# A change to a kernel

A Trainium2 kernel in Tile for eight cores. Each change is traced through the code before it is run; then its result is given, and at the end why.

## The reference

~~~python
import jax, jax.numpy as jnp
from jax import lax
import numpy as np
D_MODEL = 1024
BATCH = 1
SEQ = 256
DEPTH = 2
MLSTM_HEADS = 4
MLSTM_HEAD_DIM = D_MODEL // MLSTM_HEADS
MLSTM_WIDTH = MLSTM_HEADS * MLSTM_HEAD_DIM
MLSTM_CHUNK = 64
QK_CONV_WIDTH = 4
CONV_WIDTH = D_MODEL
SHORT_CONV_K = 3
D_FF = 3584
N_EXPERTS = 8
TOP_K = 2
N_DENSE = (DEPTH + 1) // 2
N_MOE = DEPTH // 2
ALPHA = (2 * DEPTH) ** 0.25
BETA = (8 * DEPTH) ** -0.25
LN_EPS = 1e-5
SPLIT_SIZES = (2 * MLSTM_WIDTH, MLSTM_WIDTH, MLSTM_WIDTH, MLSTM_HEADS, MLSTM_HEADS,
               CONV_WIDTH, CONV_WIDTH, CONV_WIDTH, D_MODEL, D_MODEL)
PROJ_WIDTH = sum(SPLIT_SIZES)
kernel_name = 'hybrid_mlstm_shortconv_moe_deepnorm'
def _split_points():
    pts, acc = [], 0
    for s in SPLIT_SIZES[:-1]:
        acc += s
        pts.append(acc)
    return pts
def layer_norm(x, g, b):
    xf = x.astype(jnp.float32)
    mu = xf.mean(-1, keepdims=True)
    var = jnp.square(xf - mu).mean(-1, keepdims=True)
    y = (xf - mu) * lax.rsqrt(var + LN_EPS) * g.astype(jnp.float32) + b.astype(jnp.float32)
    return y.astype(x.dtype)
def causal_depthwise_conv(u, w):
    K = w.shape[0]
    return lax.conv_general_dilated(
        u, w[:, None, :].astype(u.dtype), window_strides=(1,), padding=[(K - 1, 0)],
        dimension_numbers=('NWC', 'WIO', 'NWC'), feature_group_count=u.shape[-1])
def mlstm_chunkwise(q, k, v, i_pre, f_pre):
    Bsz, H, S, d = q.shape
    L = MLSTM_CHUNK
    nc = S // L
    f32 = jnp.float32
    lf = jax.nn.log_sigmoid(f_pre.astype(f32))
    li = i_pre.astype(f32)
    def chunks(t):
        t = t.astype(f32).reshape((Bsz, H, nc, L) + t.shape[3:])
        return jnp.moveaxis(t, 2, 0)
    qc, kc, vc, lic = chunks(q), chunks(k), chunks(v), chunks(li)
    bc = jnp.cumsum(chunks(lf), axis=-1)
    mask = jnp.tril(jnp.ones((L, L), dtype=bool))
    def step(carry, xs):
        C, n, m = carry
        qj, kj, vj, bj, lij = xs
        a = bj + m[..., None]
        Dm = bj[..., :, None] - bj[..., None, :] + lij[..., None, :]
        Dm = jnp.where(mask, Dm, -jnp.inf)
        mt = jnp.maximum(a, Dm.max(-1))
        W = jnp.exp(Dm - mt[..., None])
        scores = jnp.einsum('bhtk,bhsk->bhts', qj, kj) * W
        inter = jnp.exp(a - mt)
        num = jnp.einsum('bhts,bhsv->bhtv', scores, vj) \
            + inter[..., None] * jnp.einsum('bhtk,bhkv->bhtv', qj, C)
        den = scores.sum(-1) + inter * jnp.einsum('bhtk,bhk->bht', qj, n)
        h = num / jnp.maximum(jnp.abs(den), jnp.exp(-mt))[..., None]
        bL = bj[..., -1]
        g = bL[..., None] - bj + lij
        m_new = jnp.maximum(bL + m, g.max(-1))
        decay = jnp.exp(bL + m - m_new)
        ws = jnp.exp(g - m_new[..., None])
        kw = kj * ws[..., None]
        C_new = decay[..., None, None] * C + jnp.einsum('bhsk,bhsv->bhkv', kw, vj)
        n_new = decay[..., None] * n + kw.sum(-2)
        return (C_new, n_new, m_new), h
    init = (jnp.zeros((Bsz, H, d, d), f32), jnp.zeros((Bsz, H, d), f32), jnp.zeros((Bsz, H), f32))
    _, hs = lax.scan(step, init, (qc, kc, vc, bc, lic))
    return jnp.moveaxis(hs, 0, 2).reshape(Bsz, H, S, d)
def token_mixer(h, w_in, b_gates, conv_qk, hn_gain, conv_short, w_out):
    Bsz, S, _ = h.shape
    H, Dh, W = MLSTM_HEADS, MLSTM_HEAD_DIM, MLSTM_WIDTH
    p = h @ w_in
    qk, v, o, ig, fg, cb, cc, cx, ga, gb = jnp.split(p, _split_points(), axis=-1)
    qk = jax.nn.silu(causal_depthwise_conv(qk, conv_qk))
    q, k = jnp.split(qk, 2, axis=-1)
    heads = lambda t: t.reshape(Bsz, S, H, Dh).transpose(0, 2, 1, 3)
    i_pre = (ig + b_gates[:H]).transpose(0, 2, 1)
    f_pre = (fg + b_gates[H:]).transpose(0, 2, 1)
    hm = mlstm_chunkwise(heads(q), heads(k) * (Dh ** -0.5), heads(v), i_pre, f_pre)
    hm = hm.transpose(0, 2, 1, 3)
    mu = hm.mean(-1, keepdims=True)
    var = jnp.square(hm - mu).mean(-1, keepdims=True)
    hm = (hm - mu) * lax.rsqrt(var + LN_EPS) * hn_gain.reshape(H, Dh).astype(jnp.float32)
    y_a = jax.nn.sigmoid(o) * hm.reshape(Bsz, S, W).astype(h.dtype)
    y_b = cb * causal_depthwise_conv(cc * cx, conv_short)
    merged = jax.nn.sigmoid(ga) * y_a + jax.nn.sigmoid(gb) * y_b
    return merged @ w_out
def swiglu(h, w13, w2):
    a, b = jnp.split(h @ w13, 2, axis=-1)
    return (jax.nn.silu(a) * b) @ w2
def moe_ffn(h, w_router, w13, w2):
    Bsz, S, D = h.shape
    t = h.reshape(Bsz * S, D)
    logits = (t @ w_router).astype(jnp.float32)
    top_v, top_i = lax.top_k(logits, TOP_K)
    probs = jax.nn.softmax(top_v, axis=-1)
    gates = (jax.nn.one_hot(top_i, N_EXPERTS, dtype=jnp.float32) * probs[..., None]).sum(-2)
    out = jnp.zeros_like(t)
    for e in range(N_EXPERTS):
        out = out + gates[:, e, None].astype(t.dtype) * swiglu(t, w13[e], w2[e])
    return out.reshape(Bsz, S, D)
def setup_float32(seed: int = 0) -> dict:
    key = jax.random.key(0)
    ks = jax.random.split(key, 20)
    f32 = jnp.float32
    nrm = lambda k, shape, scale: jax.random.normal(k, shape, f32) * scale
    D, H, W, Wc = D_MODEL, MLSTM_HEADS, MLSTM_WIDTH, CONV_WIDTH
    b_gates = jnp.concatenate(
        [nrm(ks[5], (DEPTH, H), 0.1),
         jnp.linspace(3.0, 6.0, H, dtype=f32)[None, :] + nrm(ks[6], (DEPTH, H), 0.1)], axis=-1)
    return {
        'x': nrm(ks[0], (BATCH, SEQ, D), 1.0),
        'c': nrm(ks[1], (BATCH, D), 1.0),
        'w_ada': nrm(ks[2], (DEPTH, D, 6 * D), 0.5 * D ** -0.5),
        'b_ada': nrm(ks[3], (DEPTH, 6 * D), 0.02),
        'w_in': nrm(ks[4], (DEPTH, D, PROJ_WIDTH), D ** -0.5),
        'b_gates': b_gates,
        'conv_qk': nrm(ks[7], (DEPTH, QK_CONV_WIDTH, 2 * W), QK_CONV_WIDTH ** -0.5),
        'hn_gain': 1.0 + nrm(ks[8], (DEPTH, W), 0.05),
        'conv_short': nrm(ks[9], (DEPTH, SHORT_CONV_K, Wc), SHORT_CONV_K ** -0.5),
        'w_out': nrm(ks[10], (DEPTH, D, D), BETA * D ** -0.5),
        'ln_g': 1.0 + nrm(ks[11], (DEPTH, 2, D), 0.05),
        'ln_b': nrm(ks[12], (DEPTH, 2, D), 0.02),
        'dense_w13': nrm(ks[13], (N_DENSE, D, 2 * D_FF), D ** -0.5),
        'dense_w2': nrm(ks[14], (N_DENSE, D_FF, D), BETA * D_FF ** -0.5),
        'w_router': nrm(ks[15], (N_MOE, D, N_EXPERTS), D ** -0.5),
        'moe_w13': nrm(ks[16], (N_MOE, N_EXPERTS, D, 2 * D_FF), D ** -0.5),
        'moe_w2': nrm(ks[17], (N_MOE, N_EXPERTS, D_FF, D), BETA * D_FF ** -0.5),
    }
def reference_float32(x, c, w_ada, b_ada, w_in, b_gates, conv_qk, hn_gain, conv_short, w_out,
              ln_g, ln_b, dense_w13, dense_w2, w_router, moe_w13, moe_w2):
    cond = jax.nn.silu(c)
    for l in range(DEPTH):
        mod = (cond @ w_ada[l] + b_ada[l])[:, None, :]
        sh_a, sc_a, g_a, sh_f, sc_f, g_f = jnp.split(mod, 6, axis=-1)
        h = x * (1 + sc_a) + sh_a
        y = token_mixer(h, w_in[l], b_gates[l], conv_qk[l], hn_gain[l], conv_short[l], w_out[l])
        x = layer_norm(ALPHA * x + (1 + g_a) * y, ln_g[l, 0], ln_b[l, 0])
        h = x * (1 + sc_f) + sh_f
        if l % 2 == 0:
            y = swiglu(h, dense_w13[l // 2], dense_w2[l // 2])
        else:
            y = moe_ffn(h, w_router[l // 2], moe_w13[l // 2], moe_w2[l // 2])
        x = layer_norm(ALPHA * x + (1 + g_f) * y, ln_g[l, 1], ln_b[l, 1])
    return x
_drawn_inputs = setup_float32
def setup_float32(seed=0):
    import zlib
    import numpy as np
    out = dict(_drawn_inputs(seed))
    spreads = {}
    factors = {'hn_gain': 3.098}
    for name, (base, spread) in spreads.items():
        noise = np.random.default_rng([zlib.crc32(name.encode()), seed]).standard_normal(out[name].shape)
        drawn = base * np.exp(spread * noise) if base else spread * noise
        out[name] = __import__('jax').numpy.asarray(drawn.astype(out[name].dtype))
    for name, factor in factors.items():
        out[name] = (out[name] * factor).astype(out[name].dtype)
    return out
def setup_inputs():
    return {k: jnp.asarray(v).astype(jnp.bfloat16) for k, v in setup_float32(0).items()}
def reference(**inputs):
    out = reference_float32(**{k: v.astype(jnp.float32) for k, v in inputs.items()})
    return jax.tree.map(lambda v: v.astype(jnp.bfloat16), out)
~~~

## The kernel

This version passes the check below. Parts that the changes do not touch are left out, as marked.

~~~python
import numpy as np
import ml_dtypes
from concourse import mybir
import concourse.bass as bass
AF = mybir.ActivationFunctionType
ALU = mybir.AluOpType
BF = mybir.dt.bfloat16
F32 = mybir.dt.float32
I32 = mybir.dt.int32
G8 = [list(range(8))]
ALPHA = 4.0 ** 0.25
EPS = 1e-5
ALL = ("core_a", "core_b", "hbm")
SYNC = mybir.DependencyInfo(mybir.DependencyClass.Sync, mybir.DependencyReason.DATA)
def input_shard_spec():
    return {
        "hn_gain": (None, ALL),
        "conv_short": (None, None, ALL),
        "w_out": (None, ALL, None),
        "dense_w2": (None, ALL, None),
        "moe_w13": (None, "hbm", None, None),
        "moe_w2": (None, "hbm", ("core_a", "core_b"), None),
    }
def kernel(tc, ins, outs):
    nc = tc.nc
    V, S, T, P, Y = nc.vector, nc.scalar, nc.tensor, nc.gpsimd, nc.sync
# ... lines 27 to 33 left out
    io = np.tile(np.arange(1, 257, dtype=np.float32), (128, 1))
    cst_d = nc.inline_tensor(np.concatenate([eye, tri, io], 1).astype(ml_dtypes.bfloat16), name="cst_tab")
    with tc.sbuf_pool(name="wp", bufs=8) as wp, tc.sbuf_pool(name="cp", bufs=1) as cp, \
            tc.sbuf_pool(name="ap", bufs=1) as ap, \
            tc.psum_pool(name="ps", bufs=4) as ps, tc.psum_pool(name="pb", bufs=4) as pb:
        def W(shape):
            return wp.tile(shape, BF, tag="W", name="wt")
        def PS(shape, dt=F32):
            return ps.tile(shape, dt, tag="ps", name="pst")
        def PB(shape, dt=F32):
            return pb.tile(shape, dt, tag="pb", name="pbt")
        def ld(o, i, after=None):
            d = tc.keep_in_program_order(Y.dma_start(o, i))
            for ev in (after if isinstance(after, tuple) else (after,)):
                if ev is not None:
                    tc.add_manual_dep(d.ins, ev.ins.name, SYNC, reason="pace loads")
            return d
        bc = lambda c: c.unsqueeze(2).to_broadcast([128, 8, 32])
        tb = lambda c: c.unsqueeze(1).to_broadcast([128, 8, 32])
        kt = lambda t: t.rearrange("p (k t) -> p k t", k=8)
        rowsA = cp.tile([16, 128], BF, name="rowsA")
        cst = cp.tile([128, 512], BF, name="cst")
# ... lines 56 to 58 left out
        keep = tc.keep_in_program_order
        def act(*a, **k):
            return keep(S.activation(*a, **k))
        def acopy(o, i):
            return keep(S.copy(o, i))
        def preload(n):
            return keep(S.preload_act_table_set(n))
        preload("silu_and_others")
        rows = cp.tile([128, 128], BF, name="rows")
        wz = ap.tile([128, 256], BF, tag="qk3", name="wz")
        V.memset(wz[:], 0.0)
        def warm(n, rhs, w):
            po = PS([128, 256])
            for _ in range(n):
                T.matmul(po[:], w, rhs, start=True, stop=True)
        warm(20, wz[:], wz[:, 0:128])
        adaA = [None, None]
        adaB = [None, None]
        def load_ada(l, part, after=None):
            v = ins["w_ada"][l].rearrange("(k p) f -> p k f", p=128)
            if part == 0:
                adaA[l] = W([128, 8, 256])
                return ld(adaA[l][:], v[:, :, bass.ds(pid * 256, 256)], after)
            adaB[l] = W([128, 8, 512])
            return ld(adaB[l][:], v[:, :, bass.ds(pid * 512 + 2048, 512)], after)
        load_ada(0, 0)
        ld(rowsA[8:10, :], ins["b_ada"][0, bass.ds(pid * 256, 256)].rearrange("(m p) -> m p", p=128))
        xtok = ap.tile([128, 2, 1024], BF, tag="he0", name="xtok")
        ld(xtok[:], ins["x"][0].rearrange("(a p) d -> p a d", p=128))
        xown = ap.tile([32, 1024], BF, tag="yt2", name="xown")
        ld(xown[:], ins["x"][0, bass.ds(pid * 32, 32), :])
        bgs = cp.tile([128, 16], BF, name="bgs")
        ld(bgs[:], ins["b_gates"].rearrange("l g -> (l g)").partition_broadcast(128))
        cqk = cp.tile([8, 2, 256], BF, name="cqk")
        P.dma_start(cqk[:], ins["conv_qk"].rearrange("l t (j x) -> (l t) j x", j=2)[:, :, bass.ds(hd * 256, 256)])
        P.dma_start(rows[74:80, :], ins["conv_short"].rearrange("l j c -> (l j) c"))
        P.dma_start(rows[80:82, :], ins["hn_gain"][:, :])
        P.dma_start(rows[66:70, :], ins["b_ada"][0, bass.ds(pid * 512 + 2048, 512)].rearrange("(m p) -> m p", p=128))
        P.dma_start(rows[64:66, :], ins["b_ada"][1, bass.ds(pid * 256, 256)].rearrange("(m p) -> m p", p=128))
        P.dma_start(rows[70:74, :], ins["b_ada"][1, bass.ds(pid * 512 + 2048, 512)].rearrange("(m p) -> m p", p=128))
        Y.dma_start(rows[0:32, :], ins["ln_g"].rearrange("l j (k p) -> (l j k) p", p=128))
        Y.dma_start(rows[32:64, :], ins["ln_b"].rearrange("l j (k p) -> (l j k) p", p=128))
        ones = cp.tile([128, 128], BF, name="ones")
        P.memset(ones[:], 1.0)
        onesD = cp.tile([128, 128], BF, name="onesD")
        P.memset(onesD[:], 1.0 / 1024)
        onesH = cp.tile([128, 128], BF, name="onesH")
        P.memset(onesH[:], 1.0 / 256)
        onef = cp.tile([128, 256], F32, name="onef")
        P.memset(onef[:], 1.0)
        epst = cp.tile([128, 1], F32, name="epst")
        P.memset(epst[:], EPS)
        lnet = cp.tile([128, 1], F32, name="lnet")
        P.memset(lnet[:], float(np.log(EPS)))
        mixw = [{}, {}]
        def mix_g(l):
            w = mixw[l]
            w["g"] = cp.tile([128, 8, 8], BF, name="wg%d" % l)
            with nc.allow_non_contiguous_dma(reason="gate columns"):
                return ld(w["g"][:], ins["w_in"][l].rearrange("(k p) f -> p k f", p=128)[:, :, 4096:4104])
        def mix_qkv(l, s, after=None):
            w = mixw[l]
            if "qk" not in w:
                w["qk"] = W([128, 8, 768])
            ld(w["qk"][:, :, 256 * s:256 * s + 256],
               ins["w_in"][l].rearrange("(k p) f -> p k f", p=128)[:, :, bass.ds(hd * 256 + 1024 * s, 256)], after)
        def mix_r(l, s, after=None):
            w = mixw[l]
            if "r" not in w:
                w["r"] = W([128, 8, 768])
            off = (5128, 6152, 4104, 3072, 7176, 8200)[s]
            ld(w["r"][:, :, 128 * s:128 * s + 128],
               ins["w_in"][l].rearrange("(k p) f -> p k f", p=128)[:, :, bass.ds(pid * 128 + off, 128)], after)
        def mix_o(l):
            mixw[l]["o"] = ap.tile([128, 1024], BF, tag="yt3", name="wo")
            ld(mixw[l]["o"][:], ins["w_out"][l])
        dw = {}
        def load_d13(h, after=None):
            if h == 0:
                dw["13"] = W([128, 8, 896])
            w13v = ins["dense_w13"][0].rearrange("(k p) f -> p k f", p=128)
            for b in range(2):
                ld(dw["13"][:, 4 * h:4 * h + 4, 448 * b:448 * b + 448], w13v[:, 4 * h:4 * h + 4, bass.ds(pid * 448 + 3584 * b, 448)], after if b == 0 else None)
        def load_d2(h, after=None):
            if h == 0:
                dw["2"] = W([112, 4, 1024])
            ld(dw["2"][:, 2 * h:2 * h + 2], ins["dense_w2"][0].rearrange("(k p) f -> p k f", p=112)[:, 2 * h:2 * h + 2], after)
        m13 = ins["moe_w13"][0].rearrange("e (k p) f -> e p k f", p=128)
        m2 = ins["moe_w2"][0].rearrange("e (k p) f -> e p k f", p=128)
        mw = {}
        def load_moe(i, h, after=None):
            e, j = divmod(i, 3)
            if h == 0:
                mw[e, j] = W([128, 8, 896] if j < 2 else [128, 7, 1024])
            t = mw[e, j]
            if j < 2:
                ld(t[:, 4 * h:4 * h + 4, :], m13[e, :, 4 * h:4 * h + 4, bass.ds(qt * 896 + 3584 * j, 896)], after)
            elif h == 0:
                ld(t[:, 0:4, :], m2[e, :, 0:4], after)
            else:
                ld(t[:, 4:7, :], m2[e, :, 4:7], after)
        ptA = PS([128, 16], BF)
        T.transpose(ptA[:, 0:10], rowsA[0:10, :], ident[0:10, 0:10])
        cond = cp.tile([128, 8], BF, name="cond")
        act(cond[:], ptA[:, 0:8], AF.Silu)
        bA0 = cp.tile([128, 2], F32, name="bA0")
        V.tensor_copy(bA0[:], ptA[:, 8:10])
        preload("natural_log_exp_and_others")
        def allgather(o, i):
            with tc.collective(replica_groups=G8, shared_outs=[o], sems=1) as cc:
                inc = cc.remote_dma_broadcast_einops(o, i, remote_sem=cc.sems[0], repeat="R p f -> S p R f")
                cc.wait_inc(cc.sems[0], inc, acquire=[o])
        def gemv(w, n, bias, mo):
            pm = PS([128, 8])
            for m in range(n):
                for k in range(8):
                    T.matmul(pm[:, m:m + 1], w[:, k, 128 * m:128 * m + 128], cond[:, k:k + 1], start=(k == 0), stop=(k == 7))
            return V.tensor_add(mo, pm[:, 0:n], bias)
        moA0 = cp.tile([128, 2], F32, name="moA0")
        ev = gemv(adaA[0], 2, bA0[:], moA0[:])
        mgA0 = cp.tile([128, 8, 2], F32, name="mgA0")
# ... lines 180 to 206 left out
        def plus1(l, s):
            t = cp.tile([128, 8], F32, name="os%d%d" % (l, s))
            V.tensor_scalar_add(t[:], secs[l, s], 1.0)
            return t
        pq = PS([128, 2, 16], BF)
        for m in range(2):
            for j in range(2):
                T.transpose(pq[:, m, 8 * j:8 * j + 8], cqk[:, j, 128 * m:128 * m + 128], ident[0:8, 0:8])
        warm(24, wz[:], wz[:, 0:128])
        cqT = cp.tile([128, 2, 16], F32, name="cqT")
        keep(V.tensor_copy(cqT[:], pq[:]))
        bg = cp.tile([128, 4], F32, name="bg")
        keep(V.tensor_copy(bg[:], bgs[:].rearrange("p (g h) -> p g h", h=4)[:, :, bass.ds(hd, 1)].rearrange("p g h -> p (g h)")))
        wgo = [None, None]
        dgs = [None, None]
        def prep_gate(l):
            wgo[l] = cp.tile([128, 8, 2], BF, name="wgo%d" % l)
            keep(V.tensor_copy(wgo[l][:], mixw[l]["g"][:].rearrange("p k (j h) -> p k j h", h=4)[:, :, :, bass.ds(hd, 1)].rearrange("p k j h -> p k (j h)")))
        def prep_conv(l, g):
            if g == 0:
                dgs[l] = ap.tile([128, 19, 128], BF, tag="he1", name="dg")
            for m in range(2):
                for j in range(4):
                    c = 8 * g + 4 * l + j
                    keep(V.tensor_scalar_mul(dgs[l][:, m * 8 + 4 * g + j, :], ident, cqT[:, m, c:c + 1]))
        def prep_short(l):
            for j in range(3):
                keep(V.tensor_scalar_mul(dgs[l][:, 16 + j, :], ident, csh[:, 3 * l + j:3 * l + j + 1]))
        prep_conv(0, 0)
        prep_gate(0)
        os_ = {(0, 1): plus1(0, 1)}
        h0 = ap.tile([128, 8, 256], BF, tag="hc", name="h0")
        for k in range(8):
            xp = xps[k // 4][:, k % 4, :]
            if k % 8 in (0, 1, 3, 4, 6):
                V.tensor_scalar(h0[:, k, :], xp, os_[0, 1][:, k:k + 1], secs[0, 0][:, k:k + 1], ALU.mult, ALU.add)
            else:
                act(h0[:, k, :], xp, AF.Identity, bias=secs[0, 0][:, k:k + 1], scale=os_[0, 1][:, k:k + 1])
        pt = PS([128, 128], BF)
        T.transpose(pt[:, 0:82], rows[0:82, :], ident[0:82, 0:82])
        prm = cp.tile([128, 82], F32, name="prm")
        keep(V.tensor_copy(prm[:], pt[:, 0:82]))
        csh = cp.tile([128, 6], F32, name="csh")
        keep(V.tensor_scalar_mul(csh[:], prm[:, 74:80], 0.5))
        hng = cp.tile([128, 2], F32, name="hng")
        keep(V.tensor_scalar_mul(hng[:], prm[:, 80:82], 0.25))
        prep_conv(0, 1)
        prep_short(0)
        ax = [cp.tile([128, 256], BF, name="axh"), cp.tile([128, 256], BF, name="axl")]
        def split_residual(f):
            P.tensor_copy(ax[0][:], f)
            P.tensor_sub(ax[1][:], f, ax[0][:])
        xo = PS([128, 8, 32], BF)
        for k in range(8):
            T.transpose(xo[:, k, :], xown[:, 128 * k:128 * k + 128], ident[0:32, 0:32])
        xrf = cp.tile([128, 256], F32, name="xrf")
        V.tensor_scalar_mul(xrf[:], xo[:].rearrange("p k t -> p (k t)"), ALPHA)
        split_residual(xrf[:])
        def mixer(l, hr, hs, mid=None):
            w = mixw[l]
            wqk, wr, dg = w["qk"], w["r"], dgs[l]
            gps = []
            for j in range(2):
                g = PS([128, 256])
                for k in range(8):
                    T.matmul(g[:], wgo[l][:, k, 1 - j:2 - j].to_broadcast([128, 128]), hr(k), start=(k == 0), stop=(k == 7))
                gs = ap.tile([128, 256], F32, tag="gs%d" % j, name="gs")
                act(gs[:], g[:], AF.Identity, bias=bg[:, 2 * l + 1 - j:2 * l + 2 - j])
                gps.append(gs)
            fg, ig = gps
            def proj(wt, c0, m):
                pj = (PS if m % 2 else PB)([128, 256])
                for k in range(8):
                    T.matmul(pj[:], wt[:, k, c0 + 128 * m:c0 + 128 * m + 128], hr(k), start=(k == 0), stop=(k == 7))
                return pj
            na = ap.tile([128, 256], F32, tag="g0", name="na")
            V.scalar_tensor_tensor(na[:], fg[:], -1.0, fg[:], ALU.mult, ALU.min)
            act(na[:], na[:], AF.Exp)
            act(na[:], na[:], AF.Ln, bias=1.0)
            lf = ap.tile([128, 256], F32, tag="g1", name="lf")
            V.scalar_tensor_tensor(lf[:], fg[:], 0.0, na[:], ALU.min, ALU.subtract)
            Bc = ap.tile([128, 256], F32, tag="g2", name="Bc")
            V.tensor_tensor_scan(Bc[:], onef[:], lf[:], 0.0, ALU.mult, ALU.add)
            rr = ap.tile([128, 256], F32, tag="g3", name="rr")
            V.tensor_sub(rr[:], ig[:], Bc[:])
            Mc = ap.tile([128, 256], F32, tag="g4", name="Mc")
            V.tensor_tensor_scan(Mc[:], rr[:], rr[:], 0.0, ALU.max, ALU.max)
            rcol = ap.tile([128, 2], F32, tag="g5", name="rcol")
            junk = ap.tile([128, 128], F32, tag="th0", name="junk")
            for a in range(2):
                V.tensor_tensor_reduce(junk[:], rr[:, 128 * a:128 * a + 128], ident, 1.0, 0.0, ALU.mult, ALU.add, rcol[:, a:a + 1])
            us = []
            for t in range(4):
                pj = proj(wqk, 0, t)
                u = ap.tile([128, 259], BF, tag="u%d" % t, name="u")
                V.memset(u[:, 0:3], 0.0)
                V.tensor_copy(u[:, 3:259], pj[:])
                us.append(u)
            wm = []
            for a in range(2):
                n = 256 - 128 * a
                t = ap.tile([128, n], F32, tag="wm%d" % a, name="wm")
# ... lines 309 to 312 left out
            em = ap.tile([128, 256], F32, tag="g7", name="em")
# ... lines 314 to 318 left out
            for t in range(4):
# ... lines 320 to 322 left out
                s = ap.tile([128, 256], BF, tag="qk%d" % t, name="qk")
# ... lines 324 to 326 left out
            for a in range(2):
# ... lines 328 to 330 left out
                vs = ap.tile([128, 1], F32, tag="vs%d" % a, name="vs")
                vt = ap.tile([128, 256], F32, tag="vt%d" % a, name="vt")
                act(vt[:], pv[:], AF.Copy, accum_out=vs[:])
                V.tensor_scalar_mul(vs[:], vs[:], 1.0 / 256)
                v = ap.tile([128, 256], BF, tag="vc%d" % a, name="vc")
# ... lines 336 to 338 left out
            for a in range(2):
# ... lines 340 to 343 left out
                p = ap.tile([128, n], BF, tag="pT%d" % a, name="pT")
# ... lines 345 to 347 left out
            for s in range(3):
                po = proj(wr, 0, 3 + s)
                t = ap.tile([128, 256], BF, tag="th%d" % s, name="th")
# ... lines 351 to 355 left out
            gg = ap.tile([128, 256], BF, tag="gg", name="gg")
# ... lines 357 to 359 left out
            den = PS([128, 256])
            T.matmul(den[:], ones[:], pT[0][:], start=True, stop=False)
            T.matmul(den[:, 128:256], ones[:], pT[1][:], start=False, stop=True)
            nm = PB([128, 2, 256])
            for m, c0 in enumerate((eg * 128, (1 - eg) * 128)):
                T.matmul(nm[:, m, :], vc[0][:, bass.ds(c0, 128)], pT[0][:], start=True, stop=False)
                T.matmul(nm[:, m, 128:256], vc[1][:, bass.ds(c0, 128)], pT[1][:], start=False, stop=True)
            den2 = ap.tile([128, 256], F32, tag="den2", name="den2")
            act(den2[:], den[:], AF.Square)
            sq = ap.tile([128, 2, 256], BF, tag="sq", name="sq")
            act(sq[:], nm[:], AF.Square)
            dnb = ap.tile([128, 256], BF, tag="dnb", name="dnb")
            V.scalar_tensor_tensor(dnb[:], den2[:], EPS, em[:], ALU.mult, ALU.max)
            ya = ap.tile([128, 256], F32, tag="ya", name="ya")
            V.scalar_tensor_tensor(ya[:], nm[:, 0, :], hng[:, l:l + 1], gg[:], ALU.mult, ALU.mult)
            pcc = proj(wr, 0, 0)
            ms = PS([128, 256])
            T.matmul(ms[:], ident, dnb[:], start=True, stop=False)
            for m in range(2):
                T.matmul(ms[:], onesH[:], sq[:, m, :], start=False, stop=(m == 1))
            ccs = ap.tile([128, 256], BF, tag="ccs", name="ccs")
            acopy(ccs[:], pcc[:])
            rs = ap.tile([128, 256], F32, tag="rs", name="rs")
            act(rs[:], ms[:], AF.Ln)
            act(rs[:], rs[:], AF.Exp, scale=-0.5)
            pcx = proj(wr, 0, 1)
            uu = ap.tile([128, 258], BF, tag="uu", name="uu")
            V.memset(uu[:, 0:2], 0.0)
            V.tensor_mul(uu[:, 2:258], pcx[:], ccs[:])
            V.tensor_mul(ya[:], ya[:], rs[:])
            pcb = proj(wr, 0, 2)
            cbs = ap.tile([128, 256], BF, tag="cbs", name="cbs")
# ... lines 392 to 395 left out
            yb = ap.tile([128, 256], BF, tag="yb", name="yb")
            V.tensor_mul(yb[:], pu[:], cbs[:])
            mg = ap.tile([128, 256], BF, tag="mg", name="mg")
            V.tensor_add(mg[:], ya[:], yb[:])
            return mg
        def exchange(part, scale):
            yss, rvs = [], []
            pz = PB([128, 256])
            T.matmul(pz[:], ident, ax[0][:], start=True, stop=False)
            last = None
            for hf in range(2):
                ys = ap.tile([128, 8, 4, 32], BF, tag="ys%d" % hf, name="ys")
# ... lines 408 to 415 left out
                        last_s = act(dst, src, AF.Copy, scale=scale[:, d:d + 1])
                yss.append(ys)
                rvs.append(ap.tile([128, 8, 128], BF, tag="rv%d" % hf, name="rv"))
            warm(8, yss[0][:, 0:2].rearrange("p j k t -> p (j k t)"), ones[:])
            with tc.collective(replica_groups=G8, shared_outs=[r[:] for r in rvs], sems=2) as cc:
                for hf in range(2):
                    inc = cc.remote_dma_broadcast_einops(rvs[hf][:], yss[hf][:].rearrange("p j k t -> p j (k t)"), remote_sem=cc.sems[hf], rearrange="R p S f -> S p R f")
                    cc.wait_inc(cc.sems[hf], inc, acquire=[rvs[hf][:]])
            for hf in range(2):
                for r in range(8):
                    T.matmul(pz[:, 128 * hf:128 * hf + 128], ident, rvs[hf][:, r, :], start=False, stop=False)
            T.matmul(pz[:], ident, ax[1][:], start=False, stop=True)
            return pz, (last, last_s)
        def layer_norm(pz, A, B):
            zb = ap.tile([128, 256], BF, tag="zb", name="zb")
            zq = ap.tile([128, 256], BF, tag="zq", name="zq")
            V.tensor_copy(zb[:], pz[:])
            act(zq[:], pz[:], AF.Square)
            st = PS([128, 2, 32])
            for k in range(8):
                T.matmul(st[:, 0, :], onesD[:], zb[:, 32 * k:32 * k + 32], start=(k == 0), stop=(k == 7))
            for k in range(8):
                T.matmul(st[:, 1, :], onesD[:], zq[:, 32 * k:32 * k + 32], start=(k == 0), stop=(k == 7))
            mu = ap.tile([128, 32], F32, tag="mu", name="mu")
            keep(V.tensor_copy(mu[:], st[:, 0, :]))
            mu2 = ap.tile([128, 32], F32, tag="mu2", name="mu2")
            keep(V.tensor_mul(mu2[:], mu[:], mu[:]))
            vr = ap.tile([128, 32], F32, tag="vr", name="vr")
            keep(V.tensor_sub(vr[:], st[:, 1, :], mu2[:]))
            keep(V.tensor_scalar_max(vr[:], vr[:], 0.0))
            rs = ap.tile([128, 32], F32, tag="lnrs", name="lnrs")
            act(rs[:], vr[:], AF.Ln, bias=epst[:])
            act(rs[:], rs[:], AF.Exp, scale=-0.5)
            zc = ap.tile([128, 8, 32], F32, tag="zc", name="zc")
            keep(V.tensor_sub(zc[:], kt(pz[:]), tb(mu[:])))
            zA = ap.tile([128, 8, 32], F32, tag="zA", name="zA")
            keep(V.tensor_mul(zA[:], zc[:], bc(A)))
            warm(14, zq[:], ones[:])
            hb = ap.tile([128, 8, 32], BF, tag="hb", name="hb")
            keep(V.tensor_mul(zA[:], zA[:], tb(rs[:])))
            last = keep(V.tensor_add(hb[:], zA[:], bc(B)))
            return hb, zc, rs, last
        def norm_gather(pz, A, B, l, j):
            hb, zc, rs, last = layer_norm(pz, A, B)
            hg = ap.tile([128, 8, 8, 32], BF, tag="hg", name="hg")
            allgather(hg[:].rearrange("p r k t -> p r (k t)"), hb[:].rearrange("p k t -> p (k t)"))
            warm(10, hb[:].rearrange("p k t -> p (k t)"), ones[:])
            P.tensor_mul(zc[:], zc[:], tb(rs[:]))
            P.tensor_mul(zc[:], zc[:], bc(lng_a[l, j][:]))
            P.tensor_add(zc[:], zc[:], bc(lnb_a[l, j][:]))
            split_residual(zc[:].rearrange("p k t -> p (k t)"))
            return hg, last
        lng_a, lnb_a = {}, {}
        for l in range(2):
            for j in range(2):
                lng_a[l, j] = cp.tile([128, 8], F32, name="lga%d%d" % (l, j))
                P.tensor_scalar_mul(lng_a[l, j][:], lng(l, j), ALPHA)
                lnb_a[l, j] = cp.tile([128, 8], F32, name="lba%d%d" % (l, j))
                P.tensor_scalar_mul(lnb_a[l, j][:], lnb(l, j), ALPHA)
        def coefs(l, j, osc, sh):
            A = cp.tile([128, 8], F32, name="cA%d%d" % (l, j))
            V.tensor_mul(A[:], lng(l, j), osc[:])
            B = cp.tile([128, 8], F32, name="cB%d%d" % (l, j))
            V.tensor_mul(B[:], lnb(l, j), osc[:])
            V.tensor_add(B[:], B[:], sh)
            return A, B
        def contig(hg):
            hc = ap.tile([128, 8, 256], BF, tag="hc", name="hc")
            V.tensor_copy(hc[:, 0:4].rearrange("p k (r t) -> p k r t", r=8), hg[:].rearrange("p r k t -> p k r t")[:, 0:4])
            V.tensor_copy(hc[:, 4:8].rearrange("p k (r t) -> p k r t", r=8), hg[:].rearrange("p r k t -> p k r t")[:, 4:8])
            return hc
        moB0 = cp.tile([128, 4], F32, name="moB0")
        mgB0 = cp.tile([128, 8, 4], F32, name="mgB0")
        def mid0():
            gemv(adaB[0], 4, prm[:, 66:70], moB0[:])
            allgather(mgB0[:], moB0[:])
        mg = mixer(0, lambda k: h0[:, k, :], lambda k, a: h0[:, k, 128 * a:128 * a + 128], mid0)
        fB = mgB0[:].rearrange("p r m -> p (r m)")
        for s in range(4):
            secs[0, 2 + s] = fB[:, 8 * s:8 * s + 8]
        for s in (2, 4, 5):
            os_[0, s] = plus1(0, s)
        A01, B01 = coefs(0, 0, os_[0, 4], secs[0, 3])
        def wout_part(l, m):
            def f(d):
                po = (PS if d % 2 else PB)([128, 256])
                T.matmul(po[:], mixw[l]["o"][:, 128 * d:128 * d + 128], m[:], start=True, stop=True)
                return po[:]
            return f
        pz, ev = exchange(wout_part(0, mg), os_[0, 2])
        load_d2(0, ev)
        load_d2(1)
        mix_g(1)
        mix_qkv(1, 0)
        mix_qkv(1, 1)
        hg, ev = norm_gather(pz, A01[:], B01[:], 0, 0)
        mix_qkv(1, 2, ev)
        mo1 = cp.tile([128, 6], F32, name="mo1")
        mg1 = cp.tile([128, 8, 6], F32, name="mg1")
        def mod1():
            gemv(adaA[1], 2, prm[:, 64:66], mo1[:, 0:2])
            ev = gemv(adaB[1], 4, prm[:, 70:74], mo1[:, 2:6])
            allgather(mg1[:], mo1[:])
            mix_r(1, 3, ev)
            for s_ in (4, 5, 0, 1):
                mix_r(1, s_)
            prep_gate(1)
            prep_conv(1, 0)
            prep_conv(1, 1)
            prep_short(1)
        hr = lambda k, hg=hg: hg[:, :, k, :]
        preload("silu_and_others")
        gt = ap.tile([112, 4, 256], BF, tag="yt0", name="gt")
        for m in range(4):
# ... lines 530 to 533 left out
            sa = ap.tile([112, 256], F32, tag="vt%d" % (m % 2), name="sa")
# ... lines 535 to 539 left out
        f1 = cp.tile([128, 48], F32, name="f1")
# ... lines 541 to 548 left out
        def dense_part(d):
            po = (PS if d % 2 else PB)([128, 256])
            for m in range(4):
                T.matmul(po[:], dw["2"][:, m, 128 * d:128 * d + 128], gt[:, m, :], start=(m == 0), stop=(m == 3))
            return po[:]
        pz, ev = exchange(dense_part, os_[0, 5])
        wrt = cp.tile([128, 8, 8], BF, name="wrt")
# ... lines 556 to 560 left out
        def moe_next(n, after=None):
            for _ in range(n):
                if mpos[0] < 24:
                    load_moe(mpos[0] // 2, mpos[0] % 2, after)
                    mpos[0] += 1
                after = None
# ... lines 567 to 585 left out
        lg = ap.tile([128, 2, 8], F32, tag="lg", name="lg")
        V.tensor_copy(lg[:], pl[:])
        mx = ap.tile([128, 2, 8], F32, tag="mx", name="mx")
        for a in range(2):
            V.max(mx[:, a, :], lg[:, a, :])
        own = lg[:, :, bass.ds(eg * 4, 4)]
        mk = ap.tile([128, 2, 4], BF, tag="mk", name="mk")
        V.tensor_tensor(mk[:], own, mx[:, :, 1:2].to_broadcast([128, 2, 4]), ALU.is_ge)
        pp = PB([128, 2, 2, 4])
        T.matmul(pp[:, 0, 0, :], tri1, mk[:, 0, :], start=True, stop=True)
        T.matmul(pp[:, 0, 1, :], ones[:], mk[:, 0, :], start=True, stop=False)
        T.matmul(pp[:, 0, 1, :], tri1, mk[:, 1, :], start=False, stop=True)
        for a in range(2):
            T.matmul(pp[:, 1, 0, :], ones[:], mk[:, a, :], start=(a == 0), stop=(a == 1))
        posm = ap.tile([128, 2, 4], F32, tag="posm", name="posm")
        cnt = ap.tile([128, 12], I32, tag="cnt", name="cnt")
        keep(V.tensor_scalar_max(cnt[:, 0:4], pp[:, 1, 0, :], 1.0))
        keep(V.tensor_mul(posm[:], pp[:, 0], mk[:]))
        cntf = ap.tile([128, 4], F32, tag="cntf", name="cntf")
        incl = ap.tile([128, 4], F32, tag="incl", name="incl")
        base = ap.tile([128, 4], F32, tag="base", name="base")
        tfl = ap.tile([128, 2], F32, tag="tfl", name="tfl")
        def slot_bases():
            keep(V.tensor_copy(cntf[:], pp[:, 1, 0, :]))
            keep(V.tensor_tensor_scan(incl[:], onef[:, 0:4], cntf[:], 0.0, ALU.mult, ALU.add))
            keep(V.tensor_sub(base[:], incl[:], cntf[:]))
            keep(V.tensor_copy(cnt[:, 4:8], base[:]))
            for t in range(2):
                keep(V.tensor_scalar(tfl[:, t:t + 1], incl[:, 3:4], 256.5 + 128 * t, None, ALU.is_ge))
            keep(V.tensor_scalar(cnt[:, 8:10], tfl[:], 127.0, 1.0, ALU.mult, ALU.add))
            keep(V.tensor_scalar(cnt[:, 10:12], tfl[:], 1023.0, 1.0, ALU.mult, ALU.add))
        sel = {}
        def build_sel(e):
            sel[e] = ap.tile([128, 2, 256], BF, tag="g%d" % e, name="sel")
            for a in range(2):
                (P if e else V).tensor_scalar(sel[e][:, a, :], iota, posm[:, a, e:e + 1], None, ALU.is_equal)
# ... lines 622 to 624 left out
        hm = ap.tile([128, 2, 1024], BF, tag="hm", name="hm")
        for a in range(2):
            ph = PB([128, 8, 128], BF)
            for k in range(8):
                T.transpose(ph[:, k, :], hc[:, k, 128 * a:128 * a + 128], ident)
            (V.tensor_copy if a else acopy)(hm[:, a, :], ph[:].rearrange("p k c -> p (k c)"))
        def set_n(e):
            n = T.value_load(cnt[0:1, e:e + 1], min_val=1, max_val=256)
            return keep(T.move_shape([T.shape_register(e)], [[(1, n), (1, 1), (1, 1), (1, 1)]]))
        def set_c(t):
            n = T.value_load(cnt[0:1, 8 + t:9 + t], min_val=1, max_val=128)
            return keep(T.move_shape([T.shape_register(4 + t)], [[(1, n), (1, 1), (1, 1), (1, 1)]]))
        for t in range(2):
            n = S.value_load(cnt[0:1, 10 + t:11 + t], min_val=1, max_val=1024)
            last_as = S.move_shape([S.shape_register(t)], [[(1, n), (1, 1), (1, 1), (1, 1)]])
        base_r = [S.value_load(cnt[0:1, 4 + e:5 + e], min_val=0, max_val=512) for e in range(1, 4)]
        sm = ap.tile([128, 2, 1], F32, tag="sm", name="sm")
        V.tensor_add(sm[:], mx[:, :, 0:1], mx[:, :, 1:2])
        gate = ap.tile([128, 2, 4], F32, tag="gate", name="gate")
        V.scalar_tensor_tensor(gate[:], sm[:].to_broadcast([128, 2, 4]), -0.5, own, ALU.mult, ALU.add)
        act(gate[:], gate[:], AF.Tanh)
        V.tensor_scalar(gate[:], gate[:], 0.5, 0.5, ALU.mult, ALU.add)
        def dyn(ap_, r):
            return ap_.shape_from_register(r)
        he = [None] * 4
        def FX():
            fxi[0] += 1
            return fx[fxi[0] % len(fx)]
        ms_, mc_ = {}, {}
        def behind(first, f, *a, **k):
            with tc.issue_after(first.ins):
                return f(*a, **k)
        def gather(e):
            he[e] = ap.tile([128, 8, 256], BF, tag="he%d" % (e % 2), name="he")
            ms_[e] = set_n(e)
            r = T.shape_register(e)
            for q in range(4):
                pg = FX()
                for b in range(2):
                    for a in range(2):
                        behind(ms_[e], T.matmul, dyn(pg[:, b, :], r), hm[:, a, 256 * q + 128 * b:256 * q + 128 * b + 128], dyn(sel[e][:, a, :], r), start=(a == 0), stop=(a == 1))
                (V.tensor_copy if q == 3 else acopy)(he[e][:, 2 * q:2 * q + 2, :], pg[:])
        yeg = ap.tile([128, 8, 768], BF, tag="yeg", name="yeg")
        keep(P.memset(yeg[:, :, 256:512], 0.0))
        ytl = {}
        for t in range(4):
            ytl[t] = ap.tile([128, 1024], BF, tag="yt%d" % t, name="yt")
            if t > 1:
                keep(P.memset(ytl[t][:], 0.0))
        gsl = ap.tile([128, 4, 256], BF, tag="hc", name="gsl")
        sgl = {}
        def gated():
            pg_ = ap.tile([128, 2, 4], F32, tag="pg_", name="pg_")
            V.tensor_add(pg_[:], posm[:], base[:].unsqueeze(1).to_broadcast([128, 2, 4]))
            V.tensor_mul(pg_[:], pg_[:], mk[:])
            gm = ap.tile([128, 2, 4], F32, tag="gm", name="gm")
            V.tensor_mul(gm[:], gate[:], mk[:])
            s1 = ap.tile([128, 2, 2], F32, tag="s1", name="s1")
            V.tensor_reduce(s1[:, :, 0:1], pg_[:], mybir.AxisListType.X, ALU.max)
            V.tensor_reduce(s1[:, :, 1:2], pg_[:], mybir.AxisListType.X, ALU.add)
            V.tensor_sub(s1[:, :, 1:2], s1[:, :, 1:2], s1[:, :, 0:1])
            V.tensor_tensor(pg_[:], pg_[:], s1[:, :, 0:1].to_broadcast([128, 2, 4]), ALU.is_equal)
            V.tensor_mul(pg_[:], pg_[:], gm[:])
            g1 = ap.tile([128, 2, 2], F32, tag="g1s", name="g1")
            V.tensor_reduce(g1[:, :, 0:1], pg_[:], mybir.AxisListType.X, ALU.add)
            V.tensor_reduce(g1[:, :, 1:2], gm[:], mybir.AxisListType.X, ALU.add)
            V.tensor_sub(g1[:, :, 1:2], g1[:, :, 1:2], g1[:, :, 0:1])
            s1h = ap.tile([128, 2, 2], F32, tag="s1h", name="s1h")
            V.tensor_scalar(s1h[:], s1[:], -256.0, None, ALU.add)
            for a in range(2):
                sg = ap.tile([128, 2, 256], BF, tag=("g7", "gs0")[a], name="sg")
                sh_ = ap.tile([128, 2, 256], BF, tag="gs1", name="sh")
                for h in range(2):
                    sp = s1h if h else s1
                    V.tensor_scalar(sg[:, h, :], iota, sp[:, a, 0:1], g1[:, a, 0:1], ALU.is_equal, ALU.mult)
                    V.tensor_scalar(sh_[:, h, :], iota, sp[:, a, 1:2], g1[:, a, 1:2], ALU.is_equal, ALU.mult)
                P.tensor_add(sg[:], sg[:], sh_[:])
                sgl[a] = sg
        def gated_t():
            pgt = PS([128, 4, 256], BF)
            for a in range(2):
                for t in range(4):
                    T.transpose(pgt[:, t, 128 * a:128 * a + 128], sgl[a][:, t // 2, 128 * (t % 2):128 * (t % 2) + 128], ident)
            V.tensor_copy(gsl[:], pgt[:])
        def up(e, m):
            r = T.shape_register(e)
            pa = FX()
            for b, w in enumerate((mw[e, 0], mw[e, 1])):
                for k in range(8):
                    behind(ms_[e], T.matmul, dyn(pa[:, b, :], r), w[:, k, 128 * m:128 * m + 128], dyn(he[e][:, k, :], r), start=(k == 0), stop=(k == 7))
            sa = ap.tile([128, 256], F32, tag="vt%d" % (m % 2), name="sa")
            act(sa[:], pa[:, 0, :], AF.Silu)
            V.tensor_mul(gxl[e][:, m, :], sa[:], pa[:, 1, :])
        def down(e):
            r = T.shape_register(e)
            for q in range(4):
                py = FX()
                for b in range(2):
                    d = 2 * q + b
                    for m in range(7):
                        behind(ms_[e], T.matmul, dyn(py[:, b, :], r), mw[e, 2][:, m, 128 * d:128 * d + 128], dyn(gxl[e][:, m, :], r), start=(m == 0), stop=(m == 6))
                dst = yeg[:, 2 * q:2 * q + 2, bass.ds(base_r[e - 1], 256)] if e else yeg[:, 2 * q:2 * q + 2, 0:256]
                acopy(dst, py[:])
        def to_slots(t):
            pt_ = (PB if t % 2 else PS)([128, 8, 128], BF)
            for d in range(8):
                T.transpose(pt_[:, d, :], yeg[:, d, 128 * t:128 * t + 128], ident)
            src = pt_[:].rearrange("p d c -> p (d c)")
            if t < 2:
                V.tensor_copy(ytl[t][:, 0:512], src[:, 0:512])
                acopy(ytl[t][:, 512:1024], src[:, 512:1024])
            else:
                r = S.shape_register(t - 2)
                act(dyn(ytl[t][:], r), dyn(src, r), AF.Copy)
        def scatter(o_, d):
            c = slice(128 * d, 128 * d + 128)
            T.matmul(o_, ytl[0][:, c], gsl[:, 0, :], start=True, stop=False, skip_group_check=True)
            for t in (2, 3):
                for a in range(2):
                    h = slice(128 * a, 128 * a + 128)
                    behind(mc_[t - 2], T.matmul, dyn(o_[:, h], T.shape_register(2 + t)), ytl[t][:, c], dyn(gsl[:, t, h], T.shape_register(2 + t)), start=False, stop=False, skip_group_check=True)
            T.matmul(o_, ytl[1][:, c], gsl[:, 1, :], start=False, stop=True, skip_group_check=True)
        gxl = {}
        with tc.issue_after(last_as.ins):
            gather(0)
            for _ in range(3):
                fx.append(PB([128, 2, 256]))
                V.memset(fx[-1][:], 0.0)
            for e in range(4):
                gxl[e] = ap.tile([128, 7, 256], BF, tag="gx%d" % (e % 2), name="gx")
                for m in range(7):
                    up(e, m)
                    if m == 1 and e:
                        down(e - 1)
                    if m == 4 and e < 3:
                        gather(e + 1)
                    if e == 2 and m == 0:
                        gated()
                    if e == 3 and m == 0:
                        gated_t()
                    if e == 3 and m == 5:
                        mc_[0] = set_c(0)
                        mc_[1] = set_c(1)
# ... lines 768 to 772 left out
        pz = PS([128, 256])
        T.matmul(pz[:], ident, ax[0][:], start=True, stop=False)
        for hf in range(2):
            ys = ap.tile([128, 8, 4, 32], BF, tag="ys%d" % hf, name="ys")
# ... lines 777 to 787 left out
            rvs.append(ap.tile([128, 8, 128], BF, tag="rv%d" % hf, name="rv"))
# ... lines 789 to 793 left out
        for hf in range(2):
            for r in range(8):
                T.matmul(pz[:, 128 * hf:128 * hf + 128], ident, rvs[hf][:, r, :], start=False, stop=False)
        T.matmul(pz[:], ident, ax[1][:], start=False, stop=True)
        xb, _, _, _ = layer_norm(pz, lng(1, 1), lnb(1, 1))
        fp = PS([32, 8, 128], BF)
        for k in range(8):
            T.transpose(fp[:, k, :], xb[:, k, :], ident)
        fo = ap.tile([32, 1024], BF, tag="yt1", name="fo")
        V.tensor_copy(fo[:, 0:512], fp[:, 0:4].rearrange("p k c -> p (k c)"))
        acopy(fo[:, 512:1024], fp[:, 4:8].rearrange("p k c -> p (k c)"))
        fgt = W([32, 8, 768])
        fg2 = ap.tile([32, 8, 256], BF, tag="hg", name="hg")
# ... lines 807 to 814 left out
~~~

## The check

Each version is built for the chip and then run in the instruction-level simulator with its race detector on. The run must end, and the outputs must be finite and agree with the reference within bounds. A version can fail by a data race, a semaphore race, a deadlock, NaN or inf, wrong values, a read of memory that it has not written, or a refusal by the build. The simulator fills memory that was never written with NaN and refuses most reads of bytes that still belong to an earlier tile. Tile gives a tile its slot at its first write; tiles of one tag take their slots in the order in which the code first writes them, while other ready work may be reordered; a deadlock over slots is found when the kernel is built.

## Change 1, to the kernel above

~~~diff
--- before.py
+++ after.py
@@ -254,8 +254,8 @@
         prep_short(0)
         ax = [cp.tile([128, 256], BF, name="axh"), cp.tile([128, 256], BF, name="axl")]
         def split_residual(f):
-            P.tensor_copy(ax[0][:], f)
-            P.tensor_sub(ax[1][:], f, ax[0][:])
+            keep(P.tensor_copy(ax[0][:], f))
+            keep(P.tensor_sub(ax[1][:], f, ax[0][:]))
         xo = PS([128, 8, 32], BF)
         for k in range(8):
             T.transpose(xo[:, k, :], xown[:, 128 * k:128 * k + 128], ident[0:32, 0:32])
@@ -460,9 +460,9 @@
             hg = ap.tile([128, 8, 8, 32], BF, tag="hg", name="hg")
             allgather(hg[:].rearrange("p r k t -> p r (k t)"), hb[:].rearrange("p k t -> p (k t)"))
             warm(10, hb[:].rearrange("p k t -> p (k t)"), ones[:])
-            P.tensor_mul(zc[:], zc[:], tb(rs[:]))
-            P.tensor_mul(zc[:], zc[:], bc(lng_a[l, j][:]))
-            P.tensor_add(zc[:], zc[:], bc(lnb_a[l, j][:]))
+            keep(P.tensor_mul(zc[:], zc[:], tb(rs[:])))
+            keep(P.tensor_mul(zc[:], zc[:], bc(lng_a[l, j][:])))
+            keep(P.tensor_add(zc[:], zc[:], bc(lnb_a[l, j][:])))
             split_residual(zc[:].rearrange("p k t -> p (k t)"))
             return hg, last
         lng_a, lnb_a = {}, {}
@@ -717,6 +717,17 @@
             V.tensor_mul(gxl[e][:, m, :], sa[:], pa[:, 1, :])
         def down(e):
             r = T.shape_register(e)
+            if e == 3:
+                pys = [FX() for _ in range(4)]
+                for ms in (range(4), range(4, 7)):
+                    for q in range(4):
+                        for b in range(2):
+                            d = 2 * q + b
+                            for m in ms:
+                                behind(ms_[e], T.matmul, dyn(pys[q][:, b, :], r), mw[e, 2][:, m, 128 * d:128 * d + 128], dyn(gxl[e][:, m, :], r), start=(m == 0 and b == 0), stop=(m == 6), skip_group_check=True)
+                        if ms[0]:
+                            acopy(yeg[:, 2 * q:2 * q + 2, bass.ds(base_r[e - 1], 256)], pys[q][:])
+                return
             for q in range(4):
                 py = FX()
                 for b in range(2):
~~~

### Trace

1. The diff, hunk by hunk.
 - Hunk 1: the two GpSimd instructions in `split_residual` (writes `ax[0]`, `ax[1]`) are wrapped in `keep`.
 - Hunk 2: the three GpSimd instructions on `zc` in `norm_gather` are wrapped in `keep`.
 - Hunk 3: `down(3)` takes four `FX()` tiles at once. It runs m = 0..3 for all q and b, then m = 4..6, with one `start` per tile and `skip_group_check=True`. It copies each tile to `yeg` after its second part.

2. Hunk 1: is `keep` bound, and can it take these instructions? `keep = tc.keep_in_program_order` stands before `split_residual`. The kernel already wraps a GpSimd instruction, `keep(P.memset(yeg[:, :, 256:512], 0.0))`, and a subtraction, `keep(V.tensor_sub(...))`. The operands are unchanged SBUF tiles: `xrf` or `zc` in fp32, `ax` in bf16. None is in PSUM, which GpSimd cannot reach. `ax[1]` reads `ax[0]` on the same partitions and the traced dependency remains.

3. Can the added order close a cycle on GpSimd? The printed kept instructions there, in code order, are:
 - `split_residual(xrf)`;
 - three on `zc` plus two on `ax` for each `norm_gather`;
 - memset `yeg`, `ytl[2]`, `ytl[3]`.

 The first pair needs `xrf`, made from `xown` with no later GpSimd result. The `zc` group needs `rs` and `zc` of its own layer norm and `lng_a`/`lnb_a`. Those tables are written by unkept GpSimd instructions earlier in the code than any call of `norm_gather`.
 - Overwriting `ax[0]` waits for the previous exchange's `T.matmul(pz[:], ident, ax[0][:], ...)`. Overwriting `ax[1]` waits for that exchange's closing matmul, whose output `pz` feeds the very norm in question. Both waits point backwards.
 - `ytl[2]` takes the slot of `xown` (tag `yt2`), and `ytl[3]` takes that of `wo` (tag `yt3`); earlier code finishes with both.

 Every edge points from earlier to later code, so the new order adds no cycle.

4. Hunk 3, tiles: are the four `pys` distinct? `FX` returns `fx[fxi[0] % len(fx)]`. The initial contents of `fx` are in left-out lines. `gather(0)` calls `FX()` before the three appends, so the modulus must already be at least 1. After three appends the length is at least 4, and four consecutive indices modulo at least 4 differ. An appended tile is [128, 2, 256] fp32, 2·256·4 = 2048 bytes, one bank. No tile is allocated here; `FX` only hands out existing ones. `fxi` advances by four, as the removed path for e = 3 did.

5. Loops by hand for q = 0.
 - First part, b = 0: m = 0 has start true, m = 1, 2, 3 false. b = 1 (d = 1): m = 0..3, all start false.
 - Then q = 1, 2, 3 in the same way, the last d being 7.
 - Second part, q = 0: b = 0 with m = 4, 5, 6, stop at 6; b = 1 the same; then `acopy`.

 Each (q, b) gets m = 0..6 exactly once, seven products, as before. `ms[0]` is 0 for `range(4)` and 4 for `range(4, 7)`, so the copy happens only in the second part. The weight slice `128 * d` ends at 1024, the width of `mw[e, 2]`, and m reaches 6 of 7.

6. Does b = 1, which never has `start`, add to old data? The bank earlier held `up` or `gather` results, so its bits were set. The Trainium skill's PSUM page states that a `first_mm` matmul clears the written-bits of the whole 2 KiB bank over the quadrants it writes, whichever columns it addresses. The output spans 128 partitions, so all four quadrants clear. With b = 0, m = 0 writing n columns at 0, the bits at 256..256+n-1 become clear. The b = 1, m = 0 matmul overwrites and sets them; m = 1..6 add. This is the page's idiom: `first_mm` once per bank, groups on disjoint columns.

 Keeping `start` on b = 1 would have been harmful only if b = 0 resumed later, and it does: m = 4 of b = 0 comes after b = 1 opened. The condition `b == 0` is what protects the partial sum.

7. Between the parts, does anything clear these banks? For pys[0], the matmuls in between go to pys[1..3], three other banks, each with its own `start`. `down(3)` holds no `FX()` call after its list. Its call site is in the left-out lines, but the function emits its matmuls as one block. An earlier `up` that used one of these tiles must have its readers finished first, as Tile tracks those reads. Later takers of the tile come after the `acopy`.

8. Could b = 1, m = 0 be issued before the `start` of b = 0? They write different columns but one tile and bank, and need the same `gxl[3][:, 0, :]` and the same weight tile. Tile's dependency tracking works at bank level within a tensor. Moreover, b = 0 is earlier in priority, and of a previous `up` its half is read by `act` before the `tensor_mul` that reads the other. The Trainium skill's TensorE page states that matmuls start and complete in program order, so the queue order carries through to the bits. No printed line lets b = 1 go first.

9. Is the copy safe? `acopy(..., pys[q][:])` is traced after both stops, so it waits for the last matmul. It reads 256 columns per half while only n are written. The tail holds older finite contents; the appended tiles were zeroed by `V.memset(fx[-1][:], 0.0)`, and the initial tile's setup is not printed. The range read equals that of the removed path. While ScalarE reads pys[0], TensorE writes pys[1], another bank, so no bank conflict arises.

10. Indices and registers: `base_r[e - 1]` is `base_r[2]`, the third of the three loaded values. `r` is shape register 3, set by `set_n(3)` in `gather(3)` during e = 2. `ms_[3]` exists from there, so `behind(ms_[3], ...)` resolves and is not bypassed. `gxl[3]` is written by `up(3, 0..6)` at trace positions before a call after the loop; the call itself is not printed. Reads of m = 0..3 early in the block simply wait less than those of m = 6.

11. Slots: could holding four banks block a `PB` or `PS` tile needed by `down(3)` itself? `down(3)` reads only SBUF and writes these banks. A `to_slots` tile that needs their slot waits for the last `acopy`, which depends on no `to_slots`. ScalarE's kept copies are in q order, matching the TensorE order of the second part. No cycle appears.

12. Weighing: the riskiest new access is the b = 1 half opening without `start`. It is closed by `start=(m == 0 and b == 0)` together with the bank-wide clearing. The four-bank split is closed by the three appends over a non-empty `fx`, and the GpSimd ordering follows existing code order. What remains is the unprinted call site and initial `fx` entry. The forecast is a pass.

Verdict before the run: it passes the check (chance of passing: 88 in 100).

### Result

The version passed the check.

## Why change 1 passed

A near version gave wrong values:

~~~text
AssertionError: relative error 5.195690e-02 > 2e-2
assert 0.05195690432221846 < 0.02
~~~

From that version to this one:

~~~diff
--- before.py
+++ after.py
@@ -725,5 +725,5 @@
                             d = 2 * q + b
                             for m in ms:
-                                behind(ms_[e], T.matmul, dyn(pys[q][:, b, :], r), mw[e, 2][:, m, 128 * d:128 * d + 128], dyn(gxl[e][:, m, :], r), start=(m == 0), stop=(m == 6), skip_group_check=True)
+                                behind(ms_[e], T.matmul, dyn(pys[q][:, b, :], r), mw[e, 2][:, m, 128 * d:128 * d + 128], dyn(gxl[e][:, m, :], r), start=(m == 0 and b == 0), stop=(m == 6), skip_group_check=True)
                         if ms[0]:
                             acopy(yeg[:, 2 * q:2 * q + 2, bass.ds(base_r[e - 1], 256)], pys[q][:])
~~~

The place most easily broken is the pair of column halves that share one bank in each `pys[q]`. A [128, 2, 256] fp32 tile fills 2 KiB, exactly one bank. In `down(3)` the first part runs m = 0..3 for b = 0 and then for b = 1; the second part returns to b = 0 with m = 4, 5, 6. The b = 0 group is therefore still open when b = 1 begins.

The rule is the Trainium skill's PSUM page: a matmul with `first_mm` clears the written-bits of the whole bank on the quadrants it writes, and the next matmul without it overwrites where the bit is clear.

`start=(m == 0 and b == 0)` keeps this right: the one start clears both halves, b = 1 with m = 0 finds clear bits and overwrites, and all later products add.

The near version had `start=(m == 0)`. Its b = 1 start cleared the bits of the b = 0 half, so m = 4 there overwrote the sum of m = 0..3. In each tile the b = 0 half kept three of seven products, for expert 3 only. That fits a finite "relative error 5.195690e-02" against the 2e-2 bound. `skip_group_check=True` stood in both versions. The older loop, `for m in range(7)` per b, finished one half before starting the next, which protected the same `start=(m == 0)`.

On a chip. No chip run of this version is shown, and a pass in the simulator leaves that open.

The trace in hindsight. Step 6 decided it: it found the reopened b = 0 half, named `b == 0` as its protection, and the near version's run bears that out.

One sentence is false as written. Step 11 says that "`down(3)` reads only SBUF and writes these banks"; this holds for its matmuls, but its `acopy` reads `pys[q]` in PSUM and writes `yeg`. The conclusion stands, because `down(3)` takes no new tile. Step 8 leans on bank-level tracking, which gives two TensorE matmuls no more than queue order; as matmuls start and complete in program order, that order is enough here.

Steps 4, 9 and 10 rested on left-out lines for the first `fx` entry and the call of `down(3)`. The pass settles, for the simulated run, the doubts about slots, unwritten tails and the added Pool order.

To carry over. When a matmul loop is split so that an accumulation group is resumed after another group opens in the same bank and quadrants, check that only the first matmul issued in that bank carries `start` and that the groups use disjoint columns.
